# A change to a kernel

A Trainium2 kernel in raw Bass. Each change is traced through the code before it is run; then its result is given, and at the end why.

## The inputs

From the reference program:

~~~python
D_MODEL = 2048
BATCH = 1
SEQ = 256
DEPTH = 1
D_MIX = D_MODEL
D_RWKV = D_MIX // 2
RWKV_HEAD = 64
RWKV_HEADS = D_RWKV // RWKV_HEAD
D_POOL = D_MIX - D_RWKV
POOL_WINDOWS = (2, 4, 8, 16)
N_POOL_GROUPS = len(POOL_WINDOWS)
POOL_GROUP = D_POOL // N_POOL_GROUPS
DECAY_LORA = max(32, int(round(1.8 * D_RWKV ** 0.5 / 32)) * 32)
AAA_LORA = max(32, int(round(1.8 * D_RWKV ** 0.5 / 32)) * 32)
GATE_LORA = max(32, int(round(0.6 * D_RWKV ** 0.8 / 32)) * 32)
RWKV_SPLITS = (D_RWKV, 2 * D_RWKV, 3 * D_RWKV, 3 * D_RWKV + DECAY_LORA, 3 * D_RWKV + DECAY_LORA + AAA_LORA)
N_RWKV_COLS = 3 * D_RWKV + DECAY_LORA + AAA_LORA + GATE_LORA
D_IN = N_RWKV_COLS + D_POOL
D_FF = ((8 * D_MODEL // 3 + 255) // 256) * 256
CONV_WIDTH = 3
N_MOD = 6
RMS_EPS = 1e-6
GN_EPS = 64e-5
L2_EPS = 1e-12
ROPE_THETA = 500000.0
NORM_EPS = 1e-6
BLOCK = 128
MAX_POS_OFFSET = 1024
MLA_HEADS = D_MODEL // 128
MLA_NOPE = 128
MLA_ROPE = 64
MLA_V = 128
MLA_QK = MLA_NOPE + MLA_ROPE
def setup_inputs(seed=0):
    out = dict(first_inputs(seed))
    for name, value in second_inputs(seed + 1).items():
        if name != "x":
            out[name + "_2"] = value
    return out
def setup_inputs(seed=0):
    import zlib
    import numpy as np
    out = dict(_drawn_inputs(seed))
    spreads = {}
    factors = {'b_ada': 3.097,
     'w2': 2.704,
     'a0': 4.572,
     'ln_x_w': 4.393,
     'ln_x_b': 8.0,
     'pool_b': 8.0,
     'conv_b': 8.0,
     'g_pre_2': 4.044,
     'g_post_2': 5.399,
     'g_kv_2': 8.0}
    for name, (base, spread) in spreads.items():
        noise = np.random.default_rng([zlib.crc32(name.encode()), seed]).standard_normal(out[name].shape)
        drawn = base * np.exp(spread * noise) if base else spread * noise
        out[name] = jnp.asarray(drawn.astype(out[name].dtype))
    for name, factor in factors.items():
        out[name] = (out[name] * factor).astype(out[name].dtype)
    return out
~~~

## The kernel

This version passes the check below. Parts that the changes do not touch are left out, as marked.

~~~python
from contextlib import ExitStack
import concourse.bass as bass
from concourse import mybir
F32 = mybir.dt.float32
F32R = mybir.dt.float32r
I32 = mybir.dt.int32
ACT = mybir.ActivationFunctionType
ALU = mybir.AluOpType
AX = mybir.AxisListType
P = 128
T = 256
D = 2048
DT = D // P
RT = 8
CH = 64
DECAY = 0.6065306597126334
KB = 1024
BASE = 16512
C_ONES, C_ID, C_BLK, C_MU, C_LOW, C_LOWT, C_INVC = 0, 128, 256, 384, 640, 1408, 2176
C_WKV = 2240
C_ATT = 4 * 384
LEVELS = (1, 2, 4, 8, 16, 32)
WINDOWS = (2, 4, 8, 16)
PAR = {}
# ... lines 25 to 29 left out
N_PAR = sum(n for _, n in PAR.values())
class Book:
    def __init__(self):
        self.n = {}
    def up(self, name, k=1):
        self.n[name] = self.n.get(name, 0) + k
        return self.n[name]
    def at(self, name):
        return self.n.get(name, 0)
SLOTS = 4
UNIT, SLOT_OF, SLOT_BEFORE, WIDE, LANDED = {}, [], [], [], []
def lay_units():
    keys = [("lora", k) for k in range(3)] + [("pool", k) for k in range(8)] + [("rkv", k) for k in range(24)]
    first = len(keys)
    keys += [("w_out", k) for k in range(16)]
    for i in range(12):
        up = [("up", i, k) for k in range(8)] if i < 11 else []
        down = [("down", i - 1, s) for s in range(4)] if i else []
        keys += up[:2] + down + up[2:]
    keys += [("kv", k) for k in range(5)]
    for half in range(2):
        keys += [("mla", half, i, w) for i in range(4) for w in MLA_UNITS]
# ... lines 52 to 54 left out
    keys += [("dproj", k) for k in range(8)] + [("w_o", k) for k in range(16)]
    last, landed = {}, [0] * SLOTS
    for n, key in enumerate(keys):
        slot = n % SLOTS if n < first else (n - first + 2) % SLOTS
        UNIT[key] = n
        SLOT_OF.append(slot)
        SLOT_BEFORE.append(last.get(slot))
        WIDE.append({("lora", 2): 512, ("kv", 4): 1024}.get(key, 2048))
        landed[slot] += 32 if key[-1] == "qr" else 16
        LANDED.append(landed[slot])
        last[slot] = n
    return first, len(keys)
MLA_UNITS = ("kvb", "qr", "q0", "q1", "z0", "z1")
FIRST_PART, N_UNITS = lay_units()
def program(nc, xT_in, consts, att_consts, params, pos, w_ada, w_in, w2, a2, g2, pool_w, w_out, w_up, w_down,
            w_ada2, w_in2, w_kvb, w_mla, w_dil, w_o, out):
    ctx = ExitStack()
    with ctx:
        ctx.enter_context(nc.sbuf_tensor("arena", [P, (229344 - 16512) // 4 - 8], F32))
        def at(name, kb, shape, dt=F32):
            return nc.alloc_sbuf_tensor_at(name, shape, dt, offset=BASE + int(kb * KB))
        def sem(name):
            return ctx.enter_context(nc.semaphore(name))
        def sems(name, n):
            return [sem(f"{name}{k}") for k in range(n)]
        W0 = 96
        xT = at("xT", 0, [P, DT, T])
        PLACE = (48, 64, 16, 32)
        ring = [at(f"ring{s}", PLACE[s], [P, 2048]) for s in range(SLOTS)]
        WL = [at(f"w_low{s}", PLACE[s], [P, 2048], F32R) for s in range(SLOTS)]
        WH = [at(f"w_high{s}", PLACE[s] + 8, [P, 2048], F32R) for s in range(SLOTS)]
        AD = [at(f"ada{k}", 16 + 8 * k, [P, 2048]) for k in range(4)]
        AF = [at(f"adf{k}", W0 + 72 + 8 * k, [P, 2048]) for k in range(2)]
# ... lines 88 to 96 left out
        AH = at("act_high", W0, [P, DT, T], F32R)
        AL = at("act_low", W0 + 16, [P, DT, T], F32R)
# ... lines 99 to 115 left out
        AR = at("AR", W0, [P, RT, 2, 2, P])
# ... lines 117 to 127 left out
        X = [at(f"X{b}", 64 + 2 * b, [P, 4, P]) for b in range(2)]
        XT = [at(f"XT{b}", 68 + 2 * b, [P, 4, P]) for b in range(2)]
        T1 = [at(f"T1{b}", 72 + 2 * b, [P, 4, P]) for b in range(2)]
        BZ = [at(f"BZ{c}", W0 + 88 + 2 * c, [P, 4, P]) for c in range(2)]
        KZ = [at(f"KZ{c}", W0 + 92 + 2 * c, [P, 4, P]) for c in range(2)]
        UP = at("UP", W0 + 96, [P, 4, 2, P])
        VP = at("VP", W0 + 100, [P, 4, 2, P])
        Z1 = at("Z1", W0 + 104, [P, 4, P])
        stmp = at("stmp", W0 + 106, [P, 4, P])
        S = [at(f"S{g}", W0 + 56 + 2 * g, [P, 4, P]) for g in range(2)]
# ... lines 138 to 141 left out
        HH = at("hid_high", W0 + 32, [P, 4, T], F32R)
        HL = at("hid_low", W0 + 36, [P, 4, T], F32R)
# ... lines 144 to 152 left out
        BH = at("mix_high", W0 + 32, [P, 8, T], F32R)
        BL = at("mix_low", W0 + 40, [P, 8, T], F32R)
        Y = at("Y", W0 + 48, [P, DT, T])
        CKH = at("ckv_high", W0 + 64, [P, 4, T], F32R)
        CKL = at("ckv_low", W0 + 68, [P, 4, T], F32R)
# ... lines 158 to 170 left out
        PT = at("PT", W0 + 90.5, [P, 3, 384])
# ... lines 172 to 186 left out
        bank = [ctx.enter_context(nc.psum_tensor(f"bank{b}", [P, 512], F32)) for b in range(8)]
        def cc(start, n=P):
            return con[:, start:start + n]
        def flat(t):
            return t[:, :, :].rearrange("p a b -> p (a b)")
        def pr(name, k=0, n=1):
            return par[:, PAR[name][0] + k:PAR[name][0] + k + n]
# ... lines 194 to 199 left out
        f_free = sem("f_free")
        high_done = sem("high_done")
        low_done = sem("low_done")
        unit_done = sem("unit_done")
        bank_free = sems("bank_free", 4)
        x_full = sem("x_full")
# ... lines 206 to 225 left out
        XB = (4, 5, 7)
        N_ADA = 8 + 12 + 1 + 4
        K_BANK, NK = (0, 1, 2, 3, 4, 5, 7), 7
        uses, use_of = [], {}
        def use(*key):
            use_of[key] = len(uses)
            uses.append(key)
        ITS = [(tt, hg) for tt in range(2) for hg in range(2)]
# ... lines 234 to 261 left out
        def _(sp):
            B = Book()
# ... lines 264 to 267 left out
            def free(n):
                if SLOT_BEFORE[n] is not None:
                    sp.wait_ge(unit_done, SLOT_BEFORE[n] + 1)
            def load(key, src, kt=16, cols=P):
                n = UNIT[key]
                free(n)
                dst = ring[SLOT_OF[n]][:, 0:kt * cols].rearrange("p (j n) -> p j n", j=kt)
                sp.dma_start(dst, src.rearrange("(j p) n -> p j n", p=P)).then_inc(w_landed[SLOT_OF[n]], 16)
            def cols_of(w, c, k=1):
                return w[:, c:c + P * k]
            def ada_rows(w, first):
                for s in range(4):
                    if B.at("ada") >= 4:
                        sp.wait_ge(a_free, B.at("ada") - 3)
                    dst = AD[s][:, :].rearrange("p (j n) -> p j n", j=4)
                    src = w[512 * s:512 * s + 512, first:first + 512]
                    sp.dma_start(dst, src.rearrange("(j p) n -> p j n", p=P)).then_inc(a_landed[s], 16)
                    B.up("ada")
            def ada_quarter(w, first, q):
                k = B.up("adf") - 1
                if k >= 2:
                    sp.wait_ge(f_free, k - 1)
                dst = AF[k % 2][:, :].rearrange("p (j n) -> p j n", j=4)
                src = w[512 * q:512 * q + 512, first:first + 512]
                sp.dma_start(dst, src.rearrange("(j p) n -> p j n", p=P)).then_inc(f_landed[k % 2], 16)
            for t in range(8):
# ... lines 294 to 297 left out
            sp.wait_ge(a_free, 32)
            load(("lora", 2), w_in[:, 3328:3360], cols=32)
            for k in range(8):
                load(("pool", k), w_in[:, 3360 + P * k:3488 + P * k])
            for k in range(24):
                load(("rkv", k), cols_of(w_in, P * k))
            sp.wait_ge(unit_done, FIRST_PART)
            for t in range(12):
                ada_rows(w_ada, 2 * D + 512 * t)
# ... lines 307 to 313 left out
            for k in range(2, 16):
                load(("w_out", k), cols_of(w_out, P * k))
            def ups(i, ks):
                for k in ks:
                    load(("up", i, k), cols_of(w_up, i * 512 + 5632 * (k % 2) + P * (k // 2)))
            def downs(i):
                for s in range(4):
                    load(("down", i, s), w_down[i * 512:i * 512 + 512, 512 * s:512 * s + 512], kt=4, cols=512)
            for i in range(11):
                w, first = (w_ada, 5 * D + 512 * i) if i < 4 else (w_ada2, 512 * (i - 4))
                ups(i, (0, 1))
                if i:
                    downs(i - 1)
                else:
                    sp.wait_ge(gate_sp, 2)
                ada_quarter(w, first, 0)
                ups(i, (2, 3))
                ada_quarter(w, first, 1)
                ups(i, (4, 5))
                ada_quarter(w, first, 2)
                ups(i, (6, 7))
                ada_quarter(w, first, 3)
            downs(10)
            for k in range(4):
                load(("kv", k), w_in2[:, 3072 + P * k:3200 + P * k])
            load(("kv", 4), w_in2[:, 3584:3648], cols=64)
            for half in range(2):
                for i in range(4):
                    load(("mla", half, i, "kvb"), w_kvb[:, i * 512 + half * 2048:i * 512 + half * 2048 + 512], kt=4,
                         cols=512)
                    n = UNIT["mla", half, i, "qr"]
                    free(n)
                    dst = ring[SLOT_OF[n]][:, :].rearrange("p (j n) -> p j n", j=16)
# ... lines 347 to 355 left out
                for k in range(8):
                    load(("proj", half, k), w_mla[half * 1024:half * 1024 + 1024, 256 * k:256 * k + 256], kt=8, cols=256)
            for k in range(16):
                load(("gl", k), cols_of(w_in2, 15936 + P * k))
# ... lines 360 to 368 left out
            for k in range(8):
                load(("dproj", k), w_dil[:, 256 * k:256 * k + 256], kt=8, cols=256)
            for k in range(16):
                load(("w_o", k), cols_of(w_o, P * k))
# ... lines 373 to 376 left out
        def _(pool):
# ... lines 378 to 388 left out
            B = Book()
            pool.wait_ge(gate_pe, 3)
            pool.dma_start(con[:, C_BLK:C_BLK + C_ATT], att_consts).then_inc(extra_landed, 16)
            for turn in range(11):
                acc = acc2[turn % 2]
                if turn >= 2:
                    pool.wait_ge(ada_full, 8 + 17 + turn - 1)
                for q in range(4):
                    k = 4 * turn + q
                    pool.wait_ge(f_landed[k % 2], 16 * (k // 2 + 1))
                    w = AF[k % 2][:, :].rearrange("p (j n) -> p j n", j=4)
                    for j in range(4):
                        c = (0 if turn < 4 else DT) + 4 * q + j
                        col = cact[:, c:c + 1]
                        if q == j == 0:
                            ins = pool.tensor_scalar(acc[:, :], w[:, j, :], col, None, ALU.mult)
                        else:
                            pool.tensor_scalar(prod2[:, :], w[:, j, :], col, None, ALU.mult).then_inc(pool_seq, 1)
                            pool.wait_ge(pool_seq, B.up("pool_seq"))
                            ins = pool.tensor_tensor(acc[:, :], prod2[:, :], acc[:, :], ALU.add)
                        if j < 3:
                            ins.then_inc(pool_seq, 1)
                            pool.wait_ge(pool_seq, B.up("pool_seq"))
                        else:
                            ins.then_inc(f_free, 1)
                            pool.wait_ge(f_free, k + 1)
                pool.memset(small[:, 56:57], 0.0).then_inc(ada_sums, 1)
        @block.tensor
        def _(pe):
            B = Book()
            def x_bank(b):
                pe.wait_ge(x_free[b], B.up(f"x_free{b}"))
                return bank[b]
            def x_done(mm):
                mm.then_inc(x_full, 1)
                B.up("x_full")
            def ada(*accs, n=4):
                pe.wait_ge(ada_sums, B.up("ada_sums", len(accs)))
                pe.wait_ge(ada_free, B.up("ada_free"))
                for k, acc in enumerate(accs):
                    for m in range(n):
                        mm = pe.matmul(bank[6][:, n * k + m:n * k + m + 1], acc[:, m * P:m * P + P], cc(C_ONES, 1),
                                       start=True, stop=True)
                mm.then_inc(ada_full, 1)
            def begin(n, b):
                pe.wait_ge(low_done, n + 1)
                pe.wait_ge(bank_free[b], B.up(f"bank_free{b}"))
            def three(o, wh, wl, ah, al, first, last):
                pe.matmul(o, wh, ah, start=first, stop=False, skip_group_check=True)
                pe.matmul(o, wh, al, start=False, stop=False, skip_group_check=True)
                return pe.matmul(o, wl, ah, start=False, stop=last, skip_group_check=True)
            def w_parts(n, kt, cols):
                return [w[SLOT_OF[n]][:, 0:kt * cols].rearrange("p (j n) -> p j n", j=kt) for w in (WH, WL)]
            def std(key, b, cols=P):
                n = UNIT[key]
                begin(n, b)
                wh, wl = w_parts(n, 16, cols)
                for j in range(16):
                    mm = three(bank[b][0:cols, 0:T], wh[:, j], wl[:, j], AH[:, j, :], AL[:, j, :], j == 0, j == 15)
                mm.then_inc(unit_done, 1)
            def token_major(key, b):
                n = UNIT[key]
                begin(n, b)
                wh, wl = w_parts(n, 16, P)
                for tt in range(2):
                    ts = slice(tt * P, tt * P + P)
                    for j in range(16):
                        o = bank[b][:, ts]
                        pe.matmul(o, AH[:, j, ts], wh[:, j], start=j == 0, stop=False, skip_group_check=True)
                        pe.matmul(o, AH[:, j, ts], wl[:, j], start=False, stop=False, skip_group_check=True)
                        mm = pe.matmul(o, AL[:, j, ts], wh[:, j], start=False, stop=j == 15, skip_group_check=True)
                mm.then_inc(unit_done, 1)
            def proj8(key, b):
                n = UNIT[key]
                begin(n, b)
                wh, wl = w_parts(n, 8, 256)
                for m in range(2):
                    for j in range(8):
                        ms = slice(m * P, m * P + P)
                        mm = three(bank[b][:, m * T:m * T + T], wh[:, j, ms], wl[:, j, ms], BH[:, j, :], BL[:, j, :],
                                   j == 0, j == 7)
                mm.then_inc(unit_done, 1)
            def rms_sum(src, n, from_bank=None):
                o = x_bank(4)
                if from_bank is None:
                    pe.wait_ge(act_to_pe, B.up("act_to_pe"))
                else:
                    pe.wait_ge(bank_free[from_bank], B.at(f"bank_free{from_bank}") + 1)
                for j in range(n):
                    mm = pe.matmul(o[:, 0:T], cc(C_ONES), src[:, j, :], start=(j == 0), stop=(j == n - 1))
                x_done(mm)
            pe.wait_ge(inputs_landed, 64)
            rms_sum(sq, DT)
            for t in range(8):
                ada(acc0)
            pe.wait_ge(dve_to_pe, B.up("dve_to_pe"))
            std(("lora", 0), 0)
            std(("lora", 1), 1)
            std(("lora", 2), 2, cols=32)
            pe.wait_ge(extra_landed, 64)
            pe.wait_ge(act_to_pe, B.up("act_to_pe"))
            n = 0
            for j in range(RT):
                o = x_bank(XB[n % 3])
                js = slice(j * P, j * P + P)
                pe.matmul(o[:, 0:T], w2a2[:, js], tw[:, :], start=True, stop=True)
                x_done(pe.matmul(o[:, T:2 * T], w2a2[:, js], ta[:, :], start=True, stop=True))
                n += 1
            for j in range(0, RT, 2):
                o = x_bank(XB[n % 3])
                for m in range(2):
                    js = slice((j + m) * P, (j + m) * P + P)
                    pe.matmul(o[:, m * T:m * T + T], g2a[:, js], tg[:, :], start=True, stop=False)
                    mm = pe.matmul(o[:, m * T:m * T + T], g2b[:, js], tg2[:, :], start=False, stop=True)
                x_done(mm)
                n += 1
            for k in range(8):
                std(("pool", k), k % 4)
            for k in range(24):
                std(("rkv", k), k % 4)
            pe.wait_ge(extra_landed, 80)
            pe.wait_ge(dve_to_pe, B.up("dve_to_pe"))
            for g in range(4):
                o = x_bank(XB[g % 3])
                for m in range(2):
                    for k in range(2):
# ... lines 515 to 521 left out
            def k_bank(*key):
                n = use_of[key]
                if n >= NK:
                    pe.wait_ge(k_free[n % NK], n // NK)
                return bank[K_BANK[n % NK]]
            def k_done(mm):
                mm.then_inc(k_full, 1)
            def in_sbuf(*key):
                n = use_of[key]
                pe.wait_ge(k_free[n % NK], n // NK + 1)
            def block_sums(name, src):
                for k in range(4):
                    o = k_bank(name, k)
                    k_done(pe.matmul(o[:, :], cc(C_BLK), src[:, 2 * k:2 * k + 2, :], start=True, stop=True))
# ... lines 536 to 543 left out
            for it, (tt, hg) in enumerate(ITS):
                ts = slice(tt * P, tt * P + P)
                for w, src in (("B", Bt), ("K", Kt), ("V", rkv[:, 16:24, :])):
                    o = k_bank(it, "tr", w)
# ... lines 548 to 550 left out
                for hb in range(2):
                    rows = slice(64 * hb, 64 * hb + 64)
                    o = k_bank(it, "M1", hb)
                    for pl in range(4):
# ... lines 555 to 558 left out
                for k in range(2):
                    for hb in range(2):
                        rows = slice(64 * hb, 64 * hb + 64)
                        for name, lhs in (("M24", Bt), ("M35", Kt)):
                            o = k_bank(it, name, hb, k)
# ... lines 564 to 568 left out
                for lv, n in enumerate(LEVELS[1:]):
                    for hb in range(2):
                        if lv:
                            in_sbuf(it, "DX", LEVELS[lv], hb)
                            in_sbuf(it, "DXT", LEVELS[lv], hb)
                        else:
                            in_sbuf(it, "M1", hb)
                            in_sbuf(it, "M24", hb, 0)
# ... lines 577 to 601 left out
                for c in range(2):
                    cs = slice(64 * c, 64 * c + 64)
                    if c:
                        pe.wait_ge(dve_to_pe, state + 2 * it + 1)
# ... lines 606 to 619 left out
                    for pl in range(4):
                        for hb in range(2):
                            mm = pe.matmul(o[:, pl * P + 64 * hb:pl * P + 64 * hb + 64], XT[hb][:, pl, :],
                                           Z1[:, pl, 64 * hb:64 * hb + 64], start=True, stop=True)
                    k_done(mm)
                    in_sbuf(it, "U", c)
                    o = k_bank(it, "Y", c)
                    for pl in range(4):
                        j = 4 * hg + pl
                        oy = o[:, pl * 64:pl * 64 + 64]
                        pe.matmul(oy, S[hg][:, pl, :], AR[:, j, tt, 1, cs], start=True, stop=False,
                                  skip_group_check=True)
                        for hb in range(2):
                            pe.matmul(oy, UP[:, pl, hb, :], M24[:, 4 * hb + pl, 1, cs], start=False, stop=False,
                                      skip_group_check=True)
                            mm = pe.matmul(oy, VP[:, pl, hb, :], M35[:, 4 * hb + pl, 1, cs], start=False,
                                           stop=hb == 1, skip_group_check=True)
                    k_done(mm)
                    o = k_bank(it, "S", c)
                    for pl in range(4):
                        for hb in range(2):
                            pe.matmul(o[:, pl * P:pl * P + P], BZ[c][:, pl, :], UP[:, pl, hb, :], start=hb == 0,
                                      stop=False, skip_group_check=True)
                            mm = pe.matmul(o[:, pl * P:pl * P + P], KZ[c][:, pl, :], VP[:, pl, hb, :], start=False,
                                           stop=hb == 1, skip_group_check=True)
                    k_done(mm)
            pe.wait_ge(dve_to_pe, B.up("dve_to_pe", 8))
            block_sums("mean", rkv[:, 16:24, :])
            pe.wait_ge(act_to_pe, B.up("act_to_pe"))
            block_sums("var", tmp1)
            pe.wait_ge(dve_to_pe, B.up("dve_to_pe"))
            for k in range(16):
                std(("w_out", k), k % 4)
            rms_sum(sq, DT)
            pe.wait_ge(dve_to_pe, B.up("dve_to_pe"))
            def down(i, s):
                n = UNIT["down", i, s]
                begin(n, s)
                o2 = x_bank(4 + s % 2)
                wh, wl = w_parts(n, 4, 512)
                if s == 0:
                    pe.wait_ge(dve_to_pe, B.up("dve_to_pe"))
                for m in range(4):
                    o, ms = bank[s] if m < 2 else o2, slice(m * P, m * P + P)
                    for j in range(4):
                        mm = three(o[:, m % 2 * T:m % 2 * T + T], wh[:, j, ms], wl[:, j, ms],
                                   HH[:, j, :], HL[:, j, :], j == 0 and m % 2 == 0, j == 3)
                mm.then_inc(unit_done, 1)
            for i in range(12):
                if i < 11:
                    for k in range(2):
                        std(("up", i, k), k)
                if i:
                    for s in range(4):
                        down(i - 1, s)
                    ada(acc2[(i - 1) % 2])
                if i < 11:
                    for k in range(2, 8):
                        std(("up", i, k), k % 4)
            rms_sum(sq, DT)
            rms_sum(sq, DT)
            pe.wait_ge(dve_to_pe, B.up("dve_to_pe"))
            for k in range(4):
                std(("kv", k), k)
            begin(UNIT["kv", 4], 0)
            wh, wl = w_parts(UNIT["kv", 4], 16, 64)
            for j in range(16):
                mm = three(bank[0][0:64, 0:T], wh[:, j], wl[:, j], AH[:, j, :], AL[:, j, :], j == 0, j == 15)
            mm.then_inc(unit_done, 1)
            rms_sum(cksq, 4, 0)
            pe.wait_ge(dve_to_pe, B.up("dve_to_pe"))
            def turn(o, p):
                for n in range(3):
                    to = (n + 1) % 3 * P
                    mm = pe.transpose(o[:, to:to + P], p[:, n * P:n * P + P], cc(C_ID))
                return mm
            for half in range(2):
                for i in range(4):
                    kvb = UNIT["mla", half, i, "kvb"]
                    begin(kvb, 0)
                    o2 = x_bank(7)
                    wh, wl = w_parts(kvb, 4, 512)
                    for h in range(2):
                        ks = slice(256 * h, 256 * h + P)
                        for j in range(4):
                            three(bank[0][:, h * T:h * T + T], wh[:, j, ks], wl[:, j, ks], CKH[:, j, :], CKL[:, j, :],
                                  j == 0, j == 3)
                    for tt in range(2):
                        ts = slice(tt * P, tt * P + P)
                        for h in range(2):
                            vs = slice(256 * h + P, 256 * h + 256)
                            for j in range(4):
                                o = o2[:, tt * T + h * P:tt * T + h * P + P]
                                pe.matmul(o, CKH[:, j, ts], wh[:, j, vs], start=j == 0, stop=False,
                                          skip_group_check=True)
                                pe.matmul(o, CKH[:, j, ts], wl[:, j, vs], start=False, stop=False,
                                          skip_group_check=True)
                                mm = pe.matmul(o, CKL[:, j, ts], wh[:, j, vs], start=False, stop=j == 3,
                                               skip_group_check=True)
                    mm.then_inc(unit_done, 1)
                    std(("mla", half, i, "qr"), 1)
                    std(("mla", half, i, "q0"), 2)
                    std(("mla", half, i, "q1"), 3)
                    std(("mla", half, i, "z0"), 0)
                    pe.wait_ge(dve_to_pe, B.up("dve_to_pe"))
                    for h in range(2):
                        o = x_bank(4 + h)
                        rows = slice(64 * h, 64 * h + 64)
                        pairs = [(slice(0, T), slice(P, T), slice(0, T)), (slice(T, T + P), slice(0, P), slice(0, P))]
                        for os, qs, ks in pairs:
                            pe.matmul(o[:, os], qn[:, h, qs], ktn[:, h, ks], start=True, stop=False,
                                      skip_group_check=True)
                            mm = pe.matmul(o[:, os], qr[rows, qs], kpe[rows, ks], start=False, stop=True,
                                           skip_group_check=True)
                        x_done(mm)
                    std(("mla", half, i, "z1"), 1)
                    for h in range(2):
                        pe.wait_ge(dve_to_pe, B.up("dve_to_pe"))
                        x_done(turn(x_bank(4 + h), Pr[:, h, :]))
                    o = x_bank(7)
                    for h in range(2):
                        pe.wait_ge(x_free[4 + h], B.at(f"x_free{4 + h}") + 1)
                        oh = o[:, h * T:h * T + T]
                        pe.matmul(oh, vv[:, 0, h, :], PT[:, h, 0:T], start=True, stop=False, skip_group_check=True)
                        mm = pe.matmul(oh[:, P:T], vv[:, 1, h, :], PT[:, h, T:T + P], start=False, stop=True,
                                       skip_group_check=True)
                    x_done(mm)
                pe.wait_ge(mix_ready, 4 * half + 4)
                for k in range(8):
                    proj8(("proj", half, k), k % 4)
            for k in range(16):
                std(("gl", k), k % 4)
            for i in range(8):
                for n in range(6):
                    std(("dil", i, n), n % 4)
                token_major(("dil", i, 6), 2)
                token_major(("dil", i, 7), 3)
# ... lines 757 to 761 left out
                token_major(("dil", i, 8), 0)
                std(("dil", i, 9), 1)
                pe.wait_ge(dve_to_pe, B.up("dve_to_pe"))
                for g in range(3):
                    x_done(turn(x_bank(XB[g]), Pr[:, g, :]))
                std(("dil", i, 10), 2)
                for b in XB:
                    pe.wait_ge(x_free[b], B.at(f"x_free{b}") + 1)
# ... lines 770 to 775 left out
                x_done(mm)
                std(("dil", i, 11), 3)
            pe.wait_ge(mix_ready, 8 + 8)
            for k in range(8):
                proj8(("dproj", k), k % 4)
            pe.wait_ge(dve_to_pe, B.up("dve_to_pe"))
            for k in range(16):
                std(("w_o", k), k % 4)
            rms_sum(sqf, DT, 3)
        @block.scalar
        def _(act):
            B = Book()
            def split(n):
                s = SLOT_OF[n]
                act.wait_ge(w_landed[s], LANDED[n])
                act.activation(WH[s][:, 0:WIDE[n]], ring[s][:, 0:WIDE[n]], ACT.Copy).then_inc(high_done, 1)
            def ahead(n):
                n = min(n, N_UNITS - 1)
                while B.at("split") <= n:
                    split(B.up("split") - 1)
            def unit(*key, to=2):
                n = UNIT[key]
                ahead(min(n + to, FIRST_PART - 1) if n < FIRST_PART else n + to)
                act.wait_ge(unit_done, n + 1)
            def xw():
                act.wait_ge(x_full, B.up("x_full"))
            def from_dve():
                act.wait_ge(dve_to_act, B.up("dve_to_act"))
            def rms(src, scale, s=sq, o=rstd):
                act.activation(s, src, ACT.Square).then_inc(act_to_pe, 1)
                xw()
                act.activation(o[:, :], bank[4][:, 0:T], ACT.Sqrt, bias=eps[:, 0:1], scale=scale)\
                    .then_inc(x_free[4], 1)
            def modulate(shift):
                from_dve()
                for j in range(DT):
                    ins = act.activation(hf[:, j, :], hf[:, j, :], ACT.Identity, bias=mod[:, shift + j:shift + j + 1],
                                         scale=gs[:, j:j + 1])
                ins.then_inc(act_seq, 1)
                act.wait_ge(act_seq, B.up("act_seq"))
                act.activation(AH[:, :, :], hf[:, :, :], ACT.Copy).then_inc(act_to_dve, 1)
            act.wait_ge(inputs_landed, 64)
            from_dve()
# ... lines 819 to 821 left out
            def copy_raw(b, rb, rows=P):
                act.wait_ge(raw_free, B.up("raw_free"))
                act.activation(raw[rb][0:rows, 16:272], bank[b][0:rows, 0:T], ACT.Copy).then_inc(bank_free[b], 1)
# ... lines 825 to 853 left out
            def k_get(*key):
                n = use_of[key]
                act.wait_ge(k_full, n + 1)
                return bank[K_BANK[n % NK]], k_free[n % NK]
# ... lines 858 to 869 left out
            for it, (tt, hg) in enumerate(ITS):
# ... lines 871 to 884 left out
                for c in range(2):
                    rows = slice(64 * c, 64 * c + 64)
                    o, f = k_get(it, "U", c)
                    ov = o[:, :].rearrange("p (a b n) -> p a b n", a=4, b=2)
# ... lines 889 to 896 left out
            from_dve()
            act.activation(AH[:, 0:8, :], tmp2[:, :, :], ACT.Copy)
            act.activation(AH[:, 8:16, :], yp[:, :, :], ACT.Copy).then_inc(act_to_dve, 1)
            for k in range(16):
                ahead(UNIT["w_out", k] + 2)
            from_dve()
            rms(xT[:, :, :], 1.0 / D, sq[:, :, :])
            modulate(3 * DT)
            def finish():
                from_dve()
                act.activation(sil[:, :], sil[:, :], ACT.Silu).then_inc(act_to_dve, 1)
            def high(k):
                from_dve()
                act.activation(HH[:, k, :], hfu[:, :], ACT.Copy).then_inc(act_to_dve, 1)
            for i in range(12):
                for k in range(8):
                    if i < 11:
                        ahead(UNIT["up", i, k] + 2)
                    if k % 2 == 1 and (k > 1 or i):
                        high((k // 2 - 1) % 4)
                    if i < 11:
                        unit("up", i, k)
                        act.wait_ge(raw_free, B.up("raw_free"))
                        act.activation(rawu[k % 2][:, 2:T + 2], bank[k % 4][:, 0:T], ACT.Copy)\
                            .then_inc(bank_free[k % 4], 1)
                    if k % 2 == 0 and (k or i):
                        finish()
                    if k == 1 and i:
                        for s in range(4):
                            ahead(UNIT["down", i - 1, s] + 2)
                        if i == 11:
                            break
# ... lines 929 to 939 left out
            for k in range(4):
                unit("kv", k)
                act.activation(ckv[:, k, :], bank[k][:, 0:T], ACT.Copy)
                act.activation(cksq[:, k, :], bank[k][:, 0:T], ACT.Square).then_inc(bank_free[k], 1)
            unit("kv", 4)
            for h in range(2):
                act.activation(kpe[64 * h:64 * h + 64, :], bank[0][0:64, 0:T], ACT.Copy)
# ... lines 947 to 952 left out
            from_dve()
            act.activation(CKH[:, :, :], ckv[:, :, :], ACT.Copy).then_inc(act_to_dve, 1)
            for half in range(2):
                for i in range(4):
                    unit("mla", half, i, "kvb")
                    act.activation(ktn[:, :, :], bank[0][:, :], ACT.Copy).then_inc(bank_free[0], 1)
                    act.activation(vv[:, :, :, :], bank[7][:, :], ACT.Copy).then_inc(x_free[7], 1)
# ... lines 960 to 984 left out
                    from_dve()
                    act.activation(flat(BH)[:, bass.ds(i * 512, 512)], flat(af), ACT.Copy).then_inc(act_to_dve, 1)
                for k in range(8):
                    ahead(UNIT["proj", half, k] + 2)
            for i in range(4):
                for s in range(4):
# ... lines 991 to 993 left out
            for i in range(8):
# ... lines 995 to 1017 left out
                from_dve()
                act.activation(flat(BH)[:, bass.ds(i * T, T)], af[:, 0, :], ACT.Copy).then_inc(act_to_dve, 1)
                unit("dil", i, 11)
                act.activation(flat(sgl)[:, bass.ds(i * 512 + T, T)], bank[3][:, 0:T], ACT.Exp, scale=-1.0)\
                    .then_inc(bank_free[3], 1)
            for k in range(8):
                ahead(UNIT["dproj", k] + 2)
            from_dve()
            act.activation(AH[:, :, :], Y[:, :, :], ACT.Copy).then_inc(act_to_dve, 1)
            for k in range(16):
                unit("w_o", k)
# ... lines 1029 to 1033 left out
        def _(v):
            B = Book()
            f32 = lambda t: t.bitcast(F32)
            def seq(ins):
                ins.then_inc(dve_seq, 1)
                v.wait_ge(dve_seq, B.up("dve_seq"))
            def low(n):
                s = SLOT_OF[n]
                v.wait_ge(high_done, n + 1)
                v.tensor_tensor(WL[s][:, 0:WIDE[n]], ring[s][:, 0:WIDE[n]], f32(WH[s][:, 0:WIDE[n]]), ALU.subtract)\
                    .then_inc(low_done, 1)
            def ahead(*key, to=2):
                n = UNIT[key]
                n = min(n + to, (FIRST_PART if n < FIRST_PART else N_UNITS) - 1)
                while B.at("low") <= n:
                    low(B.up("low") - 1)
            def unit(*key):
                v.wait_ge(unit_done, UNIT[key] + 1)
            def xw():
                v.wait_ge(x_full, B.up("x_full"))
            def raw_tile(b):
                B.up(f"bank_free{b}")
                v.wait_ge(bank_free[b], B.at(f"bank_free{b}") + 1)
            def from_act():
                v.wait_ge(act_to_dve, B.up("act_to_dve"))
            def moved(b):
                B.up(f"x_free{b}")
                B.up("x_full")
                v.wait_ge(x_free[b], B.at(f"x_free{b}") + 1)
            def ada_turn(acc, c_col, col):
                for s in range(4):
                    v.wait_ge(a_landed[s], 16 * (B.up("ada") + 3 - s) // 4)
                    w = AD[s][:, :].rearrange("p (j n) -> p j n", j=4)
                    for j in range(4):
                        c = cact[:, c_col + 4 * s + j:c_col + 4 * s + j + 1]
                        if s == j == 0:
                            ins = v.tensor_scalar(acc[:, :], w[:, j, :], c, None, ALU.mult)
                        else:
                            ins = v.scalar_tensor_tensor(acc[:, :], w[:, j, :], c, acc[:, :], ALU.mult, ALU.add)
                        if j < 3:
# ... lines 1074 to 1078 left out
            def ada_take(col, n=4):
                v.wait_ge(ada_full, B.up("ada_full"))
                v.tensor_tensor(mod[:, bass.ds(col, n)], bank[6][:, 0:n], par[:, bass.ds(col + PAR["b_ada"][0], n)],
                                ALU.add).then_inc(ada_free, 1)
            def wide(name, n, k=0):
                return pr(name, k, n).unsqueeze(2).broadcast_to([P, n, T])
            def normed(o, src, r, n=DT):
                seq(v.reciprocal(r[:, :], r[:, :]))
                seq(v.tensor_tensor(o, src, r[:, :].unsqueeze(1).broadcast_to([P, n, T]), ALU.mult))
            def modulated(gain, m_scale):
                seq(v.scalar_tensor_tensor(gs[:, :], mod[:, m_scale:m_scale + DT], 1.0, pr(gain, 0, DT), ALU.add,
                                           ALU.mult))
                v.memset(small[:, 60:61], 0.0).then_inc(dve_to_act, 1)
                from_act()
                v.tensor_tensor(AL[:, :, :], hf[:, :, :], f32(AH[:, :, :]), ALU.subtract).then_inc(dve_to_pe, 1)
            seq(v.memset(eps[:, 1:4], 64e-5))
            v.memset(eps[:, 0:1], 1e-6).then_inc(dve_to_act, 1)
# ... lines 1096 to 1110 left out
            def shifted(b, rb, mu, rows=P):
                raw_tile(b)
                cur, prev = raw[rb][0:rows, 16:272], raw[rb][0:rows, 15:271]
                seq(v.tensor_tensor(dsh[0:rows, :], prev, cur, ALU.subtract))
                return cur, dsh[0:rows, :]
# ... lines 1116 to 1169 left out
            def k_get(*key):
                n = use_of[key]
                v.wait_ge(k_full, n + 1)
                return bank[K_BANK[n % NK]], k_free[n % NK]
            def act_moved(*key):
                n = use_of[key]
                v.wait_ge(k_free[n % NK], n // NK + 1)
            v.wait_ge(unit_done, FIRST_PART)
            v.tensor_tensor(kkn[:, :, :], k_, wide("k_k", 8), ALU.mult).then_inc(dve_to_act, 1)
            seq(v.memset(scanm[:, :, :], 1.0))
# ... lines 1180 to 1192 left out
            def tiles(t):
                return t.rearrange("p j (a n) -> p j a n", a=2)
# ... lines 1195 to 1220 left out
            def many(t, n):
                return t.unsqueeze(1).broadcast_to([P, n, t.shape[-1]])
            def mask(start, n):
                return many(cc(start).bitcast(I32), n)
            v.wait_ge(dve_to_pe, 4)
            for it, (tt, hg) in enumerate(ITS):
# ... lines 1227 to 1233 left out
                for k in range(2):
                    for hb in range(2):
                        o, f = k_get(it, "M24", hb, k)
                        ov = o[:, :].rearrange("p (q m n) -> p q m n", q=2, m=2)
                        hs = slice(4 * hb + 2 * k, 4 * hb + 2 * k + 2)
                        v.tensor_tensor(M24[:, hs, :, :].rearrange("p q m n -> p q (m n)"),
                                        o[:, :].rearrange("p (q n) -> p q n", q=2), many(cc(C_MU, 256), 2), ALU.mult)
# ... lines 1241 to 1255 left out
                for c in range(2):
                    rows = slice(64 * c, 64 * c + 64)
                    n = 2 * tt + c
                    seq(v.tensor_tensor(pcbd[:, :, :], many(cc(C_BLK), 4),
# ... lines 1260 to 1286 left out
            from_act()
            seq(v.tensor_tensor(AL[:, 0:8, :], tmp2[:, :, :], f32(AH[:, 0:8, :]), ALU.subtract))
            v.tensor_tensor(AL[:, 8:16, :], yp[:, :, :], f32(AH[:, 8:16, :]), ALU.subtract).then_inc(dve_to_pe, 1)
            v.memset(small[:, 61:62], 0.0).then_inc(gate_pe, 1)
            v.memset(small[:, 62:63], 0.0).then_inc(gate_sp, 1)
# ... lines 1292 to 1298 left out
            def taken(b):
                v.wait_ge(bank_free[b], B.at(f"bank_free{b}") + 1)
# ... lines 1301 to 1312 left out
            def conv(i, n):
                raw_tile(n % 4)
                u = rawu[n % 2]
                gate = n % 2
                o = sil[:, :] if gate else cva[n // 2 % 2][:, :]
                k = 4 * i + n // 2 + 44 * gate
                seq(v.tensor_scalar(o, u[:, 2:T + 2], pr("conv", 3 * k + 2), pr("conv_b", k), ALU.mult, ALU.add))
                seq(v.scalar_tensor_tensor(o, u[:, 1:T + 1], pr("conv", 3 * k + 1), o, ALU.mult, ALU.add))
                v.scalar_tensor_tensor(o, u[:, 0:T], pr("conv", 3 * k), o, ALU.mult, ALU.add).then_inc(raw_free, 1)
                v.wait_ge(raw_free, B.up("raw_free"))
            def gated(k):
                from_act()
                seq(v.tensor_tensor(hfu[:, :], sil[:, :], cva[k % 2][:, :], ALU.mult))
                v.memset(small[:, 61:62], 0.0).then_inc(dve_to_act, 1)
            def low_hidden(k):
                from_act()
                ins = v.tensor_tensor(HL[:, k, :], hfu[:, :], f32(HH[:, k, :]), ALU.subtract)
                if k < 3:
                    seq(ins)
                else:
                    ins.then_inc(dve_to_pe, 1)
                    v.wait_ge(dve_to_pe, B.up("dve_to_pe"))
            for i in range(12):
                for n in range(8):
                    if i < 11:
                        ahead("up", i, n)
                    if n % 2 and (n > 1 or i):
                        low_hidden((n // 2 - 1) % 4)
                    if i < 11:
                        conv(i, n)
                    if n % 2 and i < 11:
                        v.memset(small[:, 61:62], 0.0).then_inc(dve_to_act, 1)
                    elif n % 2 == 0 and (n or i):
# ... lines 1346 to 1366 left out
            def along(t, n=DT):
                return t.unsqueeze(2).broadcast_to([P, n, T])
# ... lines 1369 to 1381 left out
            INV, PI = 0.15915494309189535, 3.1415925
            C1, C2, C3 = 6.28125, 0.0019350051879882812, 3.019916e-07
            MAGIC = 12582912.0
# ... lines 1385 to 1401 left out
            def rotate(o, cos, sin, pair):
                seq(v.tensor_tensor(o, o, cos, ALU.mult))
                seq(v.tensor_tensor(pair, pair, sin, ALU.mult))
                return v.tensor_tensor(o, o, pair, ALU.add)
# ... lines 1406 to 1412 left out
            from_act()
            v.tensor_tensor(CKL[:, :, :], ckv[:, :, :], f32(CKH[:, :, :]), ALU.subtract).then_inc(dve_to_pe, 1)
            v.wait_ge(extra_landed, 96)
            def scored(b, p, scale, m):
                seq(v.scalar_tensor_tensor(p, bank[b][:, 0:384], scale, con[:, C_BLK + 384 * m:C_BLK + 384 * m + 384],
                                           ALU.mult, ALU.add))
            def opened(k):
                seq(v.tensor_scalar(k, k, 1.0, None, ALU.add))
                v.memset(small[:, 63:64], 0.0)
                seq(v.reciprocal(k, k))
            for half in range(2):
                for i in range(4):
# ... lines 1425 to 1474 left out
                    o = bass.ds(i * 512, 512)
                    v.tensor_tensor(flat(BL)[:, o], flat(af), f32(flat(BH)[:, o]), ALU.subtract).then_inc(mix_ready, 1)
                for k in range(8):
                    ahead("proj", half, k)
# ... lines 1479 to 1492 left out
            for i in range(8):
# ... lines 1494 to 1544 left out
                o = bass.ds(i * T, T)
                v.tensor_tensor(flat(BL)[:, o], af[:, 0, :], f32(flat(BH)[:, o]), ALU.subtract).then_inc(mix_ready, 1)
                ahead("dil", i, 11)
                raw_tile(3)
# ... lines 1549 to 1559 left out
            from_act()
            v.tensor_tensor(AL[:, :, :], Y[:, :, :], f32(AH[:, :, :]), ALU.subtract).then_inc(dve_to_pe, 1)
            for k in range(16):
                ahead("w_o", k)
# ... lines 1564 to 1590 left out
        before = near & ((col >= row) if m == 1 else True)
# ... lines 1592 to 1601 left out
    for first, sign in ((0, -1), (16, 1)):
# ... lines 1603 to 1605 left out
def kernel(**inputs):
# ... lines 1607 to 1610 left out
    def columns(a):
        a = np.asarray(a).reshape(-1)
        return a.reshape(-1, P).T
# ... lines 1614 to 1635 left out
    args = [nc.dram_tensor(name, a.shape, mybir.dt.from_np(a.dtype), kind="ExternalInput").ap()
            for name, a in arrays.items()]
    out = nc.dram_tensor("out", (D, T), F32, kind="ExternalOutput").ap()
# ... lines 1639 to 1642 left out
~~~

## The check

Each version is built for the chip and then run in the instruction-level simulator with its race detector on. The run must end, and the outputs must be finite and agree with the reference within bounds. A version can fail by a data race, a semaphore race, a deadlock, NaN or inf, wrong values, a read of memory that it has not written, or a refusal by the build. The simulator fills memory that was never written with NaN and refuses most reads of bytes that still belong to an earlier tile.

## Change 1, to the kernel above

~~~diff
--- before.py
+++ after.py
@@ -431,11 +431,14 @@
                                        start=True, stop=True)
                 mm.then_inc(ada_full, 1)
             def begin(n, b):
+                pe.wait_ge(high_done, n + 1)
+                pe.wait_ge(bank_free[b], B.up(f"bank_free{b}"))
+            def low_half(n):
                 pe.wait_ge(low_done, n + 1)
-                pe.wait_ge(bank_free[b], B.up(f"bank_free{b}"))
-            def three(o, wh, wl, ah, al, first, last):
+            def high_two(o, wh, ah, al, first):
                 pe.matmul(o, wh, ah, start=first, stop=False, skip_group_check=True)
                 pe.matmul(o, wh, al, start=False, stop=False, skip_group_check=True)
+            def low_one(o, wl, ah, last):
                 return pe.matmul(o, wl, ah, start=False, stop=last, skip_group_check=True)
             def w_parts(n, kt, cols):
                 return [w[SLOT_OF[n]][:, 0:kt * cols].rearrange("p (j n) -> p j n", j=kt) for w in (WH, WL)]
@@ -444,7 +447,10 @@
                 begin(n, b)
                 wh, wl = w_parts(n, 16, cols)
                 for j in range(16):
-                    mm = three(bank[b][0:cols, 0:T], wh[:, j], wl[:, j], AH[:, j, :], AL[:, j, :], j == 0, j == 15)
+                    high_two(bank[b][0:cols, 0:T], wh[:, j], AH[:, j, :], AL[:, j, :], j == 0)
+                low_half(n)
+                for j in range(16):
+                    mm = low_one(bank[b][0:cols, 0:T], wl[:, j], AH[:, j, :], j == 15)
                 mm.then_inc(unit_done, 1)
             def token_major(key, b):
                 n = UNIT[key]
@@ -463,10 +469,14 @@
                 begin(n, b)
                 wh, wl = w_parts(n, 8, 256)
                 for m in range(2):
+                    ms = slice(m * P, m * P + P)
                     for j in range(8):
-                        ms = slice(m * P, m * P + P)
-                        mm = three(bank[b][:, m * T:m * T + T], wh[:, j, ms], wl[:, j, ms], BH[:, j, :], BL[:, j, :],
-                                   j == 0, j == 7)
+                        high_two(bank[b][:, m * T:m * T + T], wh[:, j, ms], BH[:, j, :], BL[:, j, :], j == m == 0)
+                low_half(n)
+                for m in range(2):
+                    ms = slice(m * P, m * P + P)
+                    for j in range(8):
+                        mm = low_one(bank[b][:, m * T:m * T + T], wl[:, j, ms], BH[:, j, :], j == 7)
                 mm.then_inc(unit_done, 1)
             def rms_sum(src, n, from_bank=None):
                 o = x_bank(4)
@@ -662,8 +672,13 @@
                 for m in range(4):
                     o, ms = bank[s] if m < 2 else o2, slice(m * P, m * P + P)
                     for j in range(4):
-                        mm = three(o[:, m % 2 * T:m % 2 * T + T], wh[:, j, ms], wl[:, j, ms],
-                                   HH[:, j, :], HL[:, j, :], j == 0 and m % 2 == 0, j == 3)
+                        high_two(o[:, m % 2 * T:m % 2 * T + T], wh[:, j, ms], HH[:, j, :], HL[:, j, :],
+                                 j == 0 and m % 2 == 0)
+                low_half(n)
+                for m in range(4):
+                    o, ms = bank[s] if m < 2 else o2, slice(m * P, m * P + P)
+                    for j in range(4):
+                        mm = low_one(o[:, m % 2 * T:m % 2 * T + T], wl[:, j, ms], HH[:, j, :], j == 3)
                 mm.then_inc(unit_done, 1)
             for i in range(12):
                 if i < 11:
@@ -681,11 +696,7 @@
             pe.wait_ge(dve_to_pe, B.up("dve_to_pe"))
             for k in range(4):
                 std(("kv", k), k)
-            begin(UNIT["kv", 4], 0)
-            wh, wl = w_parts(UNIT["kv", 4], 16, 64)
-            for j in range(16):
-                mm = three(bank[0][0:64, 0:T], wh[:, j], wl[:, j], AH[:, j, :], AL[:, j, :], j == 0, j == 15)
-            mm.then_inc(unit_done, 1)
+            std(("kv", 4), 0, cols=64)
             rms_sum(cksq, 4, 0)
             pe.wait_ge(dve_to_pe, B.up("dve_to_pe"))
             def turn(o, p):
@@ -702,8 +713,13 @@
                     for h in range(2):
                         ks = slice(256 * h, 256 * h + P)
                         for j in range(4):
-                            three(bank[0][:, h * T:h * T + T], wh[:, j, ks], wl[:, j, ks], CKH[:, j, :], CKL[:, j, :],
-                                  j == 0, j == 3)
+                            high_two(bank[0][:, h * T:h * T + T], wh[:, j, ks], CKH[:, j, :], CKL[:, j, :],
+                                     j == h == 0)
+                    low_half(kvb)
+                    for h in range(2):
+                        ks = slice(256 * h, 256 * h + P)
+                        for j in range(4):
+                            low_one(bank[0][:, h * T:h * T + T], wl[:, j, ks], CKH[:, j, :], j == 3)
                     for tt in range(2):
                         ts = slice(tt * P, tt * P + P)
                         for h in range(2):
~~~

### Trace

1. The hunks, in order.
 - Hunk 1: `begin(n, b)` now waits on `high_done` instead of `low_done`. A new `low_half(n)` holds the `low_done` wait. `three` is split into `high_two` and `low_one`.
 - Hunk 2: `std` does all `high_two` calls, then `low_half(n)`, then all `low_one` calls on `bank[b]`.
 - Hunk 3: `proj8` gets the same split, and its start flag becomes `j == m == 0` over the two halves of one bank.
 - Hunk 4: `down` gets the same split over `bank[s]` and `o2`, still starting at `j == 0 and m % 2 == 0`.
 - Hunk 5: the open-coded `("kv", 4)` becomes `std(("kv", 4), 0, cols=64)`.
 - Hunk 6: the "kvb" key part gets the split with start flag `j == h == 0`. The value part stays after it.
 - `token_major` appears only as context, and its body is unchanged.

2. What the two semaphores mean. ACT `split(n)` waits `w_landed`, writes `WH[s]` and does `.then_inc(high_done, 1)`. DVE `low(n)` waits `v.wait_ge(high_done, n + 1)`, computes `WL[s] = ring[s] - WH[s]` and does `.then_inc(low_done, 1)`. `ring` and `WL` are both laid at `PLACE[s]`, and `WH` at `PLACE[s] + 8`. So `WL[s]` is the same 8 KiB as the raw weights, rewritten in place. With only `high_done` met, WH is valid and the WL bytes are raw or partly rewritten. Every PE read of WL therefore needs `low_done >= n + 1` or another order behind that DVE instruction.

3. `std`, for unit n. First trip: `high_two` with j = 0 reads `wh[:, 0]`, `AH`, `AL` with start=True. j = 7 and j = 15 accumulate. Then `low_half(n)` waits `low_done >= n + 1`, and 16 `low_one` calls read `wl`, with stop at j = 15. The last one carries `unit_done`. PE reads WH while DVE reads WH, and two reads do not conflict. Could the ring be refilled during the split? `free(n)` waits `unit_done` of the slot's previous unit, which follows the last `low_one`. Closed.

4. Accumulation in `std`. There is one `first_mm` per bank use, at j = 0, and 47 later matmuls without it. The Trainium skill's PSUM page says a matmul without `first_mm` accumulates where the bit is set, and that matmuls complete in program order. Reordering the products changes only fp32 rounding. Closed.

5. `proj8`. Columns 0..255 are m = 0 and 256..511 are m = 1, in one bank. Would a second start at m = 1 have harmed the open m = 0 group? Under the old order m = 0 was complete before m = 1 started. Under the new order both groups are open together, so a second start would clear the bits of m = 0. `j == m == 0` issues one start only. At m = 1, j = 0 the bits are clear in those columns, so the matmul overwrites, and later ones add. The low pass then adds to both halves. Closed by that expression.

6. `down`. m = 0 starts `bank[s]`, m = 2 starts `o2`, and m = 1 and m = 3 overwrite cleared columns. The low pass accumulates into the same columns. HH and HL are guarded by the `dve_to_pe` wait at `s == 0`, which still stands before the loop. `low_half(n)` precedes every wl read. Closed.

7. `("kv", 4)` through `std` with cols=64. `WIDE` is 1024 = 16 * 64, so `w_parts(n, 16, 64)` covers exactly the split columns. The output is `bank[0][0:64, 0:T]`, as in the removed code, and `begin` still bumps `bank_free0`. Equal.

8. "kvb". `begin(kvb, 0)`, then `high_two` for h = 0, 1 with a single start, `low_half(kvb)`, then `low_one`. The value part also reads `wl[:, j, vs]`, but it is issued after the `low_half(kvb)` wait on the same engine. Its bank 7 groups run one at a time, each with its own start, each complete before the next. Closed.

9. Every other caller of `begin` must now be checked, since its guarantee weakened. The printed callers are `std`, `token_major`, `proj8`, `down` and "kvb". `token_major` runs `begin(n, b)`, takes `wh, wl`, and issues, at tt = 0, j = 0:
 `pe.matmul(o, AH[:, j, ts], wh[:, j], start=j == 0, ...)`
 `pe.matmul(o, AH[:, j, ts], wl[:, j], start=False, ...)`.
 No `low_half(n)` appears anywhere in it. The second matmul of the function reads WL after a wait on `high_done >= n + 1` only.

10. Could another wait still order `low(n)` before that read? Take `token_major(("dil", i, 6), 2)`, with n6 the unit number of ("dil", i, 6). The preceding `std` for ("dil", i, 5) waits `low_done >= n6`, which covers unit n6 - 1, not n6. `bank_free[2]` is the release of ("dil", i, 2), an earlier unit. The DVE look-ahead is `to=2` by default, so working on unit 2 asks for lows through unit 4. `high_done >= n6 + 1` comes from ACT, and it is the very condition that lets DVE start `low(n6)`. No printed wait puts PE behind its end. The dil bodies on ACT and DVE are partly left out, but a release of bank 2 by the reader of unit 2 does not depend on `low(n6)` as far as the lines show.

11. The same holds for ("dil", i, 7) in bank 3, where the last `low_done` wait still covers only n6 - 1, two units back. For ("dil", i, 8) in bank 0, lines between are left out, so waits there may cover it. These calls occur for i = 0..7, and units 6 and 7 alone suffice.

12. Consequence. DVE writes `WL[s]` over 2048 elements while PE may read the same bytes, with nothing ordering them. If PE wins, it multiplies whole weights in place of the residue, nearly doubling that product. If DVE wins, values are right, but the pair stays unordered for the race detector.

13. Deadlock: `high_done` precedes `low_done` for the same n, so the earlier wait is weaker, and `low_half` repeats a wait the old code met. No cycle is added. `three` loses every printed caller; whether a left-out line calls it cannot be seen.

14. Weighing. The split functions close on `low_half`, the single starts and the unchanged slot release. `token_major` lost its only wait on `low_done` and still reads `wl`. That missing order exists on every schedule, while wrong values depend on timing. The forecast is a data race on the `w_low` bytes of the first token-major dilated unit, between the DVE subtract and the PE matmul.

Verdict before the run: it fails with a data race (chance of passing: 4 in 100).

### Result

The version failed with a data race.

~~~text
RaceCondition: Single-core race (core 0)
READ(w_low1_55) without proper synchronization with prior op WRITE(w_low1_55) which is DVE instruction #1967, but this READ is only synchronized with DVE instructions through #1961.
Prior Instruction I-31879 : DVE TensorTensor wait:S[high_done]>=275 out=[dt.float32r@w_low1_55_set:[[2048, 128], [1, 2048]]] in=[dt.float32@ring1_51_set:[[2048, 128], [1, 2048]], dt.float32@w_high1_59_set:[[2048, 128], [1, 2048]]] op=AluOpType.subtract  update:S[low_done]++1
Current Instruction I-18313 :  PE Matmult out=[dt.float32@bank2_set:[[512, 128], [1, 128]]] in=[dt.float32r@w_low1_55_set:[[2048, 128], [1, 128]], dt.float32r@act_high_77_set:[[4096, 128], [1, 128]]] start_tensor_calc=False stop_tensor_calc=False tile_size=(128, 128) tile_position=(0, 0) 
~~~

## Trying a fix

Steps 9 and 10 found it. The prior DVE write waits `high_done>=275`, so it is `low(274)` on `w_low1`; the PE read goes into `bank2`, likely ("dil", 0, 6). `token_major` needs `low_half(n)`; placed before its loops, one line covers all three of its uses.

~~~diff
--- before.py
+++ after.py
@@ -456,4 +456,5 @@
                 n = UNIT[key]
                 begin(n, b)
+                low_half(n)
                 wh, wl = w_parts(n, 16, P)
                 for tt in range(2):
~~~

`low_half(n)` waits for `low_done >= n + 1` before any `wl` read in `token_major`, restoring the order that function had, while the split in the others stays. No increment or count changes, `low(n)` itself waits only for `high_done`, and `token_major` met this same wait before change 1, so no cycle appears. The risk is a left-out reader of WL, or an order that the early `low_done` wait also gave elsewhere. The printed bank and `dve_to_pe` waits make that unlikely. Chance of passing: 92 in 100.

The patched version passed the check.

The run confirms that the added `low_half(n)` removes the race and brings in no new failure; the patched version was not run on a chip. The patch cures the fault. It leaves `token_major` unsplit, as change 1 did: its `wh` products wait for `low_done`, as they did before change 1, while the other functions keep their split. The naming of ("dil", 0, 6) was marked likely and rests on left-out unit keys. No other printed place needs mending.

## Why change 1 failed

The deciding rule, that a read of WL must wait for `low_done`, comes from the code. Before the change `begin` itself held that wait, so `token_major` was protected without a line of its own. The Trainium skill's architecture page says that engines run in parallel and synchronize only through semaphores, so a chip could read raw weights. Wrong values there are timing-dependent and not run.

The trace in hindsight. The forecast was right. Steps 9 and 10 decided it, and they hold. The message confirms the first pair named. Step 11's unit 7 in bank 3 is not shown by the run, but the same added line covers it. Step 11 left unit 8 open over left-out lines, and step 10 also rested partly on them. The patched version passed with the single-start expressions of steps 5, 6 and 8 unchanged, so the simulator raised nothing against them. That the two orders give different values, as step 12 says, is not run.

To carry over. When a wait is moved out of a shared helper into a new one, list every caller of the old helper and check that each one reading the guarded buffer now calls the new one first or is ordered behind the write in another way, including callers the diff shows only as context or not at all.
